# A change to a kernel

A Trainium2 kernel in Tile. Each change is traced through the code before it is run; then its result is given, and at the end why.

## The inputs

From the reference program:

~~~python
D_MODEL = 1024
BATCH = 1
SEQ = 2048
DEPTH = 1
N_META = 16
HEAD_DIM = 64
N_HEADS = D_MODEL // HEAD_DIM
N_KV_HEADS = N_HEADS // 4
GQA_GROUP = N_HEADS // N_KV_HEADS
WINDOW = 128
ATTN_BLOCK = 128
ROPE_THETA = 500000.0
ROPE_DIM = HEAD_DIM // 4
ML_HEADS = 4
ML_V_DIM = D_MODEL // ML_HEADS
ML_QK_DIM = ML_V_DIM // 2
ML_CHUNK = 64
CONV_WIDTH = 4
RMS_EPS = 1e-6
LN_EPS = 1e-6
NEG_BIG = -1e30
ATTN_WIDTH = N_HEADS * HEAD_DIM
KV_WIDTH = N_KV_HEADS * HEAD_DIM
ML_QK_WIDTH = ML_HEADS * ML_QK_DIM
ML_WIDTH = ML_HEADS * ML_V_DIM
SPLIT_SIZES = (ATTN_WIDTH, KV_WIDTH, KV_WIDTH, ATTN_WIDTH,
               2 * ML_QK_WIDTH, ML_WIDTH, ML_HEADS, ML_HEADS, ML_WIDTH, ML_WIDTH,
               D_MODEL, D_MODEL)
IN_WIDTH = sum(SPLIT_SIZES)
SPLIT_POINTS = tuple(int(c) for c in np.cumsum(SPLIT_SIZES)[:-1])
kernel_name = "hybrid_swa_sink_mlstm_gated_merge"
_drawn_inputs = setup_inputs
def setup_inputs(seed: int = 0) -> dict:
    key = jax.random.key(seed)
    ks = jax.random.split(key, 16)
    nrm = jax.random.normal
    x = nrm(ks[0], (BATCH, SEQ, D_MODEL), jnp.float32)
    meta_tokens = nrm(ks[1], (N_META, D_MODEL), jnp.float32)
    norm_pre = 1.0 + 0.01 * nrm(ks[2], (DEPTH, D_MODEL), jnp.float32)
    w_in = nrm(ks[3], (DEPTH, D_MODEL, IN_WIDTH), jnp.float32) * D_MODEL ** -0.5
    attn_sinks = 0.5 * nrm(ks[4], (DEPTH, N_HEADS), jnp.float32)
    conv_w = nrm(ks[5], (DEPTH, CONV_WIDTH, 2 * ML_QK_WIDTH), jnp.float32) * CONV_WIDTH ** -0.5
    conv_b = 0.01 * nrm(ks[6], (DEPTH, 2 * ML_QK_WIDTH), jnp.float32)
    i_bias = 0.1 * nrm(ks[7], (DEPTH, ML_HEADS), jnp.float32)
    f_bias = 3.0 + 3.0 * jax.random.uniform(ks[8], (DEPTH, ML_HEADS), jnp.float32)
    mlstm_gate_bias = jnp.concatenate([i_bias, f_bias], axis=-1)
    mlstm_head_norm = 1.0 + 0.01 * nrm(ks[9], (DEPTH, ML_WIDTH), jnp.float32)
    w_attn_out = nrm(ks[10], (DEPTH, ATTN_WIDTH, D_MODEL), jnp.float32) * ATTN_WIDTH ** -0.5
    w_mlstm_out = nrm(ks[11], (DEPTH, ML_WIDTH, D_MODEL), jnp.float32) * ML_WIDTH ** -0.5
    w_out = nrm(ks[12], (DEPTH, D_MODEL, D_MODEL), jnp.float32) * D_MODEL ** -0.5
    norm_post = 1.0 + 0.01 * nrm(ks[13], (DEPTH, D_MODEL), jnp.float32)
    return {"x": x, "meta_tokens": meta_tokens, "norm_pre": norm_pre, "w_in": w_in,
            "attn_sinks": attn_sinks, "conv_w": conv_w, "conv_b": conv_b,
            "mlstm_gate_bias": mlstm_gate_bias, "mlstm_head_norm": mlstm_head_norm,
            "w_attn_out": w_attn_out, "w_mlstm_out": w_mlstm_out, "w_out": w_out,
            "norm_post": norm_post}
def setup_inputs(seed=0):
    import zlib
    import numpy as np
    out = dict(_drawn_inputs(seed))
    spreads = {}
    factors = {'norm_pre': 3.849,
     'attn_sinks': 64.0,
     'conv_b': 64.0,
     'mlstm_head_norm': 51.111,
     'norm_post': 43.069}
    for name, (base, spread) in spreads.items():
        noise = np.random.default_rng([zlib.crc32(name.encode()), seed]).standard_normal(out[name].shape)
        drawn = base * np.exp(spread * noise) if base else spread * noise
        out[name] = __import__('jax').numpy.asarray(drawn.astype(out[name].dtype))
    for name, factor in factors.items():
        out[name] = (out[name] * factor).astype(out[name].dtype)
    return out
~~~

## The kernel

This version passes the check below. Parts that the changes do not touch are left out, as marked.

~~~python
from contextlib import ExitStack
import numpy as np
import concourse.bass as bass
import concourse.tile as tile
from concourse import mybir
from concourse._compat import with_exitstack
F32 = mybir.dt.float32
R = mybir.dt.float32r
BF = mybir.dt.bfloat16
I32 = mybir.dt.int32
AF = mybir.ActivationFunctionType
ALU = mybir.AluOpType
PSUM = bass.MemoryType.PSUM
DRAM = bass.MemoryType.DRAM
D = 1024
SEQ = 2048
NM = 16
KT = D // 128
NB = SEQ // 128
SB = 512
NH = 16
NG = 4
HD = 64
MH = 4
MV = 256
VW = MV + 2
EPS = 1e-6
HALF_BLOCKS = 8
# ... lines 29 to 32 left out
SBH = HALF_BLOCKS * 128 // SB
# ... lines 34 to 38 left out
SPLIT_LEAD = 2
C_Q, C_K, C_V, C_AZ, C_MQK, C_MV, C_I, C_F, C_O, C_MZ, C_GA, C_GM = (
# ... lines 41 to 43 left out
def _plan():
# ... lines 45 to 52 left out
    def fblock(tiles):
        plan.append(("F", tiles, sum((ft[t] for t in tiles), [])))
    def tg(g):
        cols = _r(C_Q + 256 * g, 256) + _r(C_K + 64 * g, 64) + _r(C_V + 64 * g, 64)
        if g == 0:
            cols += _r(C_I, 8)
        plan.append(("A", g, cols))
    def th(h):
# ... lines 61 to 77 stand in the diff
    tt, stt, ts = V.tensor_tensor, V.scalar_tensor_tensor, V.tensor_scalar
    def pool(name, bufs=1, space=None, es=ctx):
        kw = {} if space is None else {"space": space}
# ... lines 81 to 95 stand in the diff
    G.memset(mh_t, -0.5)
    ones_t = ctile("ones", [128, 128])
    V.memset(ones_t, 1.0)
    S.activation(ctile("act0", [128, 1]), ones_t[:, 0:1], AF.Square)
    def raw_loads(tiles, t0):
        for k in range(KT):
            nc.sync.dma_start(out=tiles[k], in_=xT[k, :, t0:t0 + SB])
    gpre_t = ctile("gpre", [128, KT])
    ident_t = ctile("ident", [128, 128])
    sink_t = ctile("sinks", [128, NH])
    negs_t = ctile("negs", [128, NH])
    cw_t = ctile("cw", [128, KT, 4])
    cb_t = ctile("cb", [128, KT])
    gb_t = ctile("gb", [128, 8])
    hn_t = ctile("hn", [128, KT])
# ... lines 111 to 114 left out
        for t, src in ((ident_t, ident), (rope_t, rope)):
            nc.sync.dma_start(out=t, in_=src)
    def late_consts():
        for t, src in ((sink_t, negs.partition_broadcast(128)), (bm_t, bmask), (sel_t, sel),
                       (gb_t, gbias.partition_broadcast(128)), (cw_t, cw), (cb_t, cb), (hn_t, hnorm)):
            nc.sync.dma_start(out=t, in_=src)
        ts(negs_t, sink_t, -1.0, None, ALU.mult)
    um_t = ctile("um", [128, 128])
    G.affine_select(um_t, ones_t, pattern=[[1, 128]], compare_op=ALU.is_gt, fill=0.0, base=0, channel_multiplier=-1)
    um_t = um_t.bitcast(I32)
    big_t = ctile("big", [128, 1])
    G.memset(big_t, BIG)
# ... lines 127 to 142 stand in the diff
            seq[0] += 1
# ... lines 144 to 152 stand in the diff
            his.append(hi)
            los.append(lo)
            if first:
                each(k, 1)
        return his, los
# ... lines 158 to 164 left out
    kcar = [ctile(f"kcar{g}", [128, 2, 128], R) for g in range(NG)]
    vcar = [ctile(f"vcar{g}", [128, 2, HD], R) for g in range(NG)]
    mcar = ctile("mcar", [1, MH])
    V.memset(mcar, 0.0)
# ... lines 169 to 175 stand in the diff
            kw = {} if bufs is None else {"bufs": bufs}
            return wk.tile(shape, dt, name=name, **kw)
        def meta_tokens():
            mss = wt("mss", [128, 2], bufs=1)
            for i in range(2):
                xs = stage.tile([128, SB], F32, name="xs")
# ... lines 182 to 190 left out
            mps = ps_p.tile([128, SB], F32, name="pj")
# ... lines 192 to 195 left out
        def meta_proj(wh, wl, c0, n, dst):
            ps = ps_a.tile([128, SB], F32, name="acc")
            i = 0
            for k in range(KT):
                for w in (wh[k], wl[k]):
                    T.matmul(ps[0:48, :n], lhsT=um[:, k, :], rhs=w[:, c0:c0 + n],
                             start=(i == 0), stop=(i == 2 * KT - 1))
                    i += 1
            tmp = stage.tile([128, SB], F32, name="xs")
            S.copy(tmp[:NM, :n], ps[32:32 + NM, :n])
            tt(dst, ps[0:NM, :n], tmp[:NM, :n], ALU.add)
        def apply_rope(view, pos, nh, p):
            c = rope_t[:p, pos:pos + 1, 0:16].broadcast_to([p, nh, 16])
            sn = rope_t[:p, pos:pos + 1, 16:24].broadcast_to([p, nh, 8])
            sp = rope_t[:p, pos:pos + 1, 24:32].broadcast_to([p, nh, 8])
            a = wt("ropa", [128, 6, 16], bufs=1)
            b = wt("ropb", [128, 6, 16], bufs=1)
            G.tensor_tensor(a[:p, :nh], view[:, :, 0:16], c, ALU.mult)
            G.tensor_tensor(b[:p, :nh, 0:8], view[:, :, 8:16], sn, ALU.mult)
            G.tensor_tensor(b[:p, :nh, 8:16], view[:, :, 0:8], sp, ALU.mult)
# ... lines 216 to 221 stand in the diff
        def slot():
            clock[0] += 1
            if queue and clock[0] >= clock[1] and clock[0] % SLOTS == CHAIN_PHASE:
                spawn(queue.pop(0))
                clock[1] = clock[0] + ATT_SLOTS
            for ch in list(active):
                if ch[0] <= clock[0]:
                    try:
                        ch[0] = clock[0] + next(ch[1])
                    except StopIteration:
                        active.remove(ch)
        def drain(all_=False):
            while queue or (all_ and active):
                slot()
        GTs = [None] * NHALF
        def gates(c, gt_raw, nb):
            n = nb * 4
            bi = gb_t[:, 0:4].rearrange("p (a h) -> p a h", a=1).broadcast_to([128, nb, 4])
            bf_ = gb_t[:, 4:8].rearrange("p (a h) -> p a h", a=1).broadcast_to([128, nb, 4])
            def gtile(nm):
# ... lines 242 to 248 stand in the diff
            tt(e, e, ff, ALU.min)
            S.activation(e, e, AF.Exp)
            ts(d, e, 2.0, None, ALU.add)
            V.reciprocal(d, d)
            tt(w, e, d, ALU.mult)
            tt(w2_, w, w, ALU.mult)
# ... lines 255 to 264 left out
            sc = stage.tile([128, SB], F32, name="xs")
            lr = sc[:n, 0:256]
            V.tensor_copy(lr, tr[:n, 0:256])
            X = stage.tile([128, SB], F32, name="xs").rearrange("p (a t) -> p a t", a=4)[:n]
# ... lines 269 to 274 left out
            t2 = ps_t.tile([128, SB], F32, name="tr")
# ... lines 276 to 286 left out
            t2 = ps_t.tile([128, SB], F32, name="tr")
# ... lines 288 to 300 left out
            t3 = ps_t.tile([128, SB], F32, name="tr")
# ... lines 302 to 314 left out
            kv = stage.tile([128, SB], F32, name="xs")[:NM, 0:200]
# ... lines 316 to 328 left out
        def attn_front(g, b, ps, rs=None):
            def put(dst, src):
                if rs is None:
                    S.copy(dst, src)
                else:
                    S.activation(dst, src, AF.Copy, scale=rs)
            qkv = wt("qkv", [128, 384], bufs=8)
            put(qkv[:, 0:320], ps[:, 0:320])
# ... lines 337 to 343 stand in the diff
            stt(vt[:, 1], ps[:, 320:384], 1.0 if rs is None else rs, f(vt)[:, 0], ALU.mult, ALU.subtract)
            return attn_block(g, b, qkv, vt, vp, last)
        def attn_block(g, b, qkv, vt, vp, last):
            tr = ps_t.tile([128, SB], F32, name="tr")
            for i in range(3):
                T.transpose(out=tr[:, 128 * i:128 * i + 128], in_=qkv[:, 128 * i:128 * i + 128], identity=ident_t)
# ... lines 350 to 359 left out
            if b > 0:
                src = f(kcar[g]) if b % HALF_BLOCKS == 0 else f(kring[0])[:, :, 144:272]
# ... lines 362 to 366 left out
            P = wt("P", [128, 4, 144], bufs=1)
            mn = wt("mn", [128, 16])
            c0 = 0 if b > 0 else 128
            for pr in range(2):
# ... lines 371 to 383 left out
                for pa in range(2):
                    S.activation(P[:, 2 * pa + pr], sp[:, pa, 128:272], AF.Exp, bias=mn[:, 2 * pr + pa:2 * pr + pa + 1],
                                 scale=-1.0, accum_out=mn[:, 4 + 2 * pr + pa:5 + 2 * pr + pa])
# ... lines 387 to 403 left out
            pc = wt("pc", [128, 2, 4, 128], R, bufs=1)
# ... lines 405 to 407 left out
            if b > 0:
                pp = wt("pp", [128, 2, 4, 128], R, bufs=1)
# ... lines 410 to 426 left out
            for i, (l, r) in enumerate(ops):
                T.matmul(acc, lhsT=l, rhs=r.rearrange("p s q -> p (s q)"), start=(i == 0), stop=(i == len(ops) - 1))
            bs = stage.tile([128, SB], F32, name="xs")[0:64]
            S.copy(bs, acc[64:128])
            ao = wt("ao", [128, 2, 128], bufs=1)
            aov = ao.rearrange("p a q -> p (a q)")
# ... lines 433 to 438 stand in the diff
            th = stage.tile([128, SB], F32, name="xs")
            S.activation(th[:, :n], acc[:, :n], AF.Tanh, scale=0.5)
            stt(dst, th[:, :n], 1.0, acc[:, :n], ALU.add, ALU.mult)
        def conv_sb(kind, h, ps, dst):
            tix = h if kind == "q" else 4 + h
            raw = wt("raw", [128, SB + 3], bufs=1)
            G.tensor_copy(raw[:, 0:3], halo[tix])
            S.copy(raw[:, 3:], ps)
            acc = stage.tile([128, SB], F32, name="xs")
            S.activation(acc, ps, AF.Identity, bias=cb_t[:, tix:tix + 1], scale=cw_t[:, tix, 3:4])
            G.tensor_copy(halo[tix], raw[:, SB:SB + 3])
            conv_silu(acc, raw, dst, tix, SB)
# ... lines 451 to 458 stand in the diff
            for i in range(2):
                T.transpose(out=tr[:, 32 * i:32 * i + NM], in_=qk[:, 128 * i:128 * i + 128],
                            identity=ident_t[:NM, :NM])
                V.tensor_copy(raw[:, i, 3:], tr[:, 32 * i:32 * i + NM])
                V.tensor_copy(halo[4 * i + h], raw[:, i, NM:NM + 3])
            acc = wt("caccm", [128, NM], bufs=1)
            S.activation(acc, raw[:, 1, 3:], AF.Identity, bias=cb_t[:, 4 + h:5 + h], scale=cw_t[:, 4 + h, 3:4])
            km = wt("kTm", [128, NM], bufs=1)
            conv_silu(acc, raw[:, 1], km, 4 + h, NM)
            kmeta[0] = km
        def mlstm_meta(h, wh, wl, GT):
            v1 = stage.tile([128, SB], F32, name="xs")[:NM, 0:MV + 1]
# ... lines 471 to 475 left out
            kw = stage.tile([128, SB], F32, name="xs")[:NM, 0:128]
# ... lines 477 to 492 left out
        def mlstm_block(h, b, j, ps, qT, kT, GT, mrep):
            v1 = wt("v1", [128, 2, VW], R, bufs=3)
# ... lines 495 to 501 left out
        def mlstm_chain(h, b, j, v1, tho, qT, kT, GT, mrep):
# ... lines 503 to 519 left out
            dws = wt("dws", [128, 2, 2, 128], R)
# ... lines 521 to 543 left out
            th = ps_t.tile([128, SB], F32, name="tr")
# ... lines 545 to 549 left out
        def token_scales(c, s):
            ss = wt("ss", [128, 2, 4])
            r0 = c * HALF_BLOCKS * 128 + s * SB
            rs = wt("rs", [128, 2, 4], bufs=4)
            rsn[s] = rs
            for i in range(4):
                for j in range(2):
                    xs = stage.tile([128, SB], F32, name="xs")
# ... lines 558 to 562 left out
        def raw_first():
            tiles = [wt("P", [128, 4, 144], bufs=1).rearrange("p s q -> p (s q)")]
            tiles += [wt("pmb", [128, 4, 128], bufs=1).rearrange("p s q -> p (s q)")]
            tiles += [wt("v1", [128, 2, VW], bufs=3).rearrange("p a n -> p (a n)") for _ in range(3)]
            tiles += [wt("qs", [128, 2, 2, 128], bufs=1).rearrange("p a b q -> p (a b q)")]
            tiles += [wt("dws", [128, 2, 2, 128]).rearrange("p a b q -> p (a b q)") for _ in range(2)]
            return [t[:, 0:SB] for t in tiles]
        ssum = [None]
        def unscaled(s, k):
            src = raw_x[s][k]
            un = units.tile([128, 2, SB], R, name="un")
# ... lines 574 to 576 left out
                sq = stage.tile([128, SB], F32, name="xs")
# ... lines 578 to 586 left out
        def first_scales():
            ps = ps_a.tile([128, SB], F32, name="acc")
            for i in range(4):
                T.matmul(ps[:, i:i + 1], lhsT=ssum[0][:, 128 * i:128 * i + 128], rhs=ones_t[:, 0:1],
                         start=True, stop=True)
            rs = wt("rs", [128, 2, 4], bufs=4)
# ... lines 593 to 609 stand in the diff
                            in_=rs[:, 1, i:i + 1].broadcast_to([128, 128]), identity=ident_t)
            us = []
            yield us
            for k in range(KT):
                if k in (3, 6):
# ... lines 615 to 620 stand in the diff
                else:
                    S.copy(un[:, 0], xs)
                (G if k in pool else V).tensor_tensor(un[:, 1], xs, f(un)[:, 0], ALU.subtract)
                us.append(un)
        def token_proj(us, o, wh, wl, w, ps=None):
            if ps is None:
                ps = ps_p.tile([128, SB], F32, name="pj")
# ... lines 628 to 636 left out
        def feat_proj(us, i, wh, wl):
            ps = ps_p.tile([128, SB], F32, name="pj")
            n = 0
            for k in range(KT):
                for a, ww in ((0, wh), (1, wh), (0, wl)):
# ... lines 642 to 644 left out
                    if n % SLOT == 0 and n < 3 * KT:
                        slot()
            return ps
        def evict_f(nm, ix, ps, c, s, qT, kT):
            if nm in "qk":
                conv_sb(nm, ix, ps, (qT if nm == "q" else kT)[:, s * SB:(s + 1) * SB])
                return
# ... lines 652 to 665 stand in the diff
            banks += [two[:, 0], two[:, 1]]
            for m in range(4 * KT):
                k, i = divmod(m, 4)
                if m == 23:
                    first_scales()
                for n, (a, ww) in enumerate(((0, wh), (0, wl), (1, wh))):
# ... lines 672 to 674 left out
        for c in range(NHALF):
            b0 = c * HALF_BLOCKS
            nb = HALF_BLOCKS + (1 if c == 0 else 0)
            gt_raw = wt("gtr", [128, HALF_BLOCKS + 1, 8], bufs=1)
            if c == 0:
                G.memset(gt_raw[:, 0, 0:4], -BIG)
                G.memset(gt_raw[:, 0, 4:8], BIG)
# ... lines 682 to 689 stand in the diff
                        T.matmul(warm[:, 0:128], lhsT=ones_t, rhs=ones_t, start=True, stop=True)
                    raw_x = [raw_first(), None]
                    u[0] = [None] * KT
                    def each(k, ph):
                        if ph == 0:
                            nc.sync.dma_start(out=raw_x[0][k], in_=xT[k, :, 0:SB])
                            if k == 0:
# ... lines 697 to 713 stand in the diff
                                mt = meta_tokens()
                                next(mt)
                                u[1] = [unscaled(1, k) for k in range(KT)]
                                for _ in token_scales(0, 1):
# ... lines 718 to 726 left out
                            rs = rsn[i // 4][:, 1, i % 4:i % 4 + 1]
                        else:
                            ps = token_proj(u[i // 4], (i % 4) * 128, wh, wl, w)
                        with (tc.high_priority(offset=60) if rs is not None else ExitStack()):
                            chains.append(attn_front(arg, b0 + i, ps, rs))
                            if arg == 0 and rs is not None:
                                S.activation(gt_raw[:, i + nb - HALF_BLOCKS, :], ps[:, 384:392], AF.Copy, scale=rs)
                            elif arg == 0:
                                V.tensor_copy(gt_raw[:, i + nb - HALF_BLOCKS, :], ps[:, 384:392])
                        if c == 0 and i == 6:
                            start(attn_meta(arg, wh, wl, gt_raw))
# ... lines 738 to 748 stand in the diff
                                late = None
                        elif late is not None:
                            r_ = next(late, None)
                            if u[1] is None:
                                u[1] = r_
                                next(late)
                            if i == 3:
                                late = None
                    if c == 0:
                        clock[1] = max(clock[1], clock[0] + 4)
# ... lines 759 to 764 stand in the diff
                    for i in range(HALF_BLOCKS):
                        mrep = max_rows(c, i + nb - HALF_BLOCKS, arg)
                        ps = token_proj(u[i // 4], (i % 4) * 128, wh, wl, w)
                        if c == 0 and i == 0:
                            start(mlstm_meta(arg, wh, wl, GTs[c]))
                        if c > 0 and i == 0:
                            split_state(arg)
# ... lines 772 to 791 stand in the diff
                            t0 = (c + 1) * HALF_BLOCKS * 128
                            if n == 0:
# ... lines 794 to 892 stand in the diff
    a = {k: np.asarray(v) for k, v in inputs.items()}
    x = a["x"][0]
    w_in = a["w_in"][0]
    r = {}
    r["x"] = x
    r["xT"] = x.T.reshape(KT, 128, SEQ)
    r["mx"] = a["meta_tokens"]
# ... lines 900 to 907 stand in the diff
    r["gbias"] = a["mlstm_gate_bias"][0]
    r["hnorm"] = a["mlstm_head_norm"][0].reshape(KT, 128).T
    r["gpost"] = a["norm_post"][0]
    inv = np.float32(500000.0) ** (-np.arange(0, 16, 2, dtype=np.float32) / np.float32(16))
    ang = np.arange(NM + SEQ, dtype=np.float32)[:, None] * inv[None, :].astype(np.float32)
    cos, sin = np.cos(ang), np.sin(ang)
# ... lines 914 to 923 left out
def kernel(**inputs):
# ... lines 925 to 928 left out
    for name, a in _layout(inputs).items():
        arrays[f"in_{name}"] = a
        args.append(nc.dram_tensor(f"in_{name}", a.shape, mybir.dt.from_np(a.dtype), kind="ExternalInput").ap())
    args.append(nc.dram_tensor("out_0_dram", (SEQ, D), F32, kind="ExternalOutput").ap())
# ... lines 933 to 936 left out
~~~

## The check

Each version is built for the chip and then run in the instruction-level simulator with its race detector on. The run must end, and the outputs must be finite and agree with the reference within bounds. A version can fail by a data race, a semaphore race, a deadlock, NaN or inf, wrong values, a read of memory that it has not written, or a refusal by the build. The simulator fills memory that was never written with NaN and refuses most reads of bytes that still belong to an earlier tile. Tile gives a tile its slot at its first write; tiles of one tag take their slots in the order in which the code first writes them, while other ready work may be reordered; a deadlock over slots is found when the kernel is built.

## Change 1, to the kernel above

~~~diff
--- before.py
+++ after.py
@@ -61,17 +61,15 @@
         plan.append(("M", h, _r(C_MV + MV * h, MV) + _r(C_O + MV * h, MV)))
     for i in range(4):
         tg(i)
-        fblock([("ga", i), ("q", i), ("k", i), ("ga", i + 4)])
+        fblock([("q", i), ("k", i)])
         th(i)
-        if i < 3:
-            fblock([("az", 2 * i), ("az", 2 * i + 1), ("mz", 2 * i), ("mz", 2 * i + 1)])
-    fblock([("az", 6), ("az", 7), ("mz", 6), ("mz", 7)])
-    fblock([("gm", i) for i in range(4)])
-    fblock([("gm", i) for i in range(4, 8)])
+        if i % 2:
+            fblock([("ga", 2 * i - 2 + j) for j in range(4)])
     return plan
 PLAN = _plan()
+MATS = ("az", "mz", "gm", "att", "hm", "out")
 @with_exitstack
-def hybrid_layer(ctx: ExitStack, tc: tile.TileContext, x, xT, mx, mxT, gpre, w_all, w2, negs, cw, cb,
+def hybrid_layer(ctx: ExitStack, tc: tile.TileContext, x, xT, mx, mxT, gpre, w_all, wq, negs, cw, cb,
                  gbias, hnorm, gpost, rope, ident, sel, bmask, out):
     nc = tc.nc
     V, S, G, T = nc.vector, nc.scalar, nc.gpsimd, nc.tensor
@@ -81,15 +79,17 @@
         return es.enter_context(tc.tile_pool(name=name, bufs=bufs, **kw))
     const = pool("const")
     dram = pool("dram", 1, DRAM)
-    units = pool("units", 16)
-    wp = pool("wp", 9)
-    stage = pool("stage", 4)
-    ps_p = pool("ps_p", 2, PSUM)
-    ps_s = pool("ps_s", 1, PSUM)
-    ps_t = pool("ps_t", 2, PSUM)
-    ps_a = pool("ps_a", 2, PSUM)
+    es1 = ExitStack()
+    mconst = pool("mconst", 1, None, es1)
+    units = pool("units", 16, None, es1)
+    wp = pool("wp", 9, None, es1)
+    stage = pool("stage", 4, None, es1)
+    ps_p = pool("ps_p", 2, PSUM, es1)
+    ps_s = pool("ps_s", 1, PSUM, es1)
+    ps_t = pool("ps_t", 2, PSUM, es1)
+    ps_a = pool("ps_a", 2, PSUM, es1)
     def ctile(name, shape, dt=F32):
-        return const.tile(shape, dt, name=name)
+        return (const if name in ("mhalf", "hn") else mconst).tile(shape, dt, name=name)
     def f(t):
         return t.bitcast(F32)
     mh_t = ctile("mhalf", [128, HALF_BLOCKS + 1])
@@ -127,16 +127,60 @@
     mr_d = dram.tile([NHALF, 4 * (HALF_BLOCKS + 1), 128], F32, name="mr_d")
     att_d = dram.tile([KT, 128, SEQ], F32, name="att_d")
     hm_d = dram.tile([KT, 128, SEQ], F32, name="hm_d")
-    gate_d = {n: dram.tile([KT, 128, SEQ], F32, name=f"{n}_d") for n in ("az", "mz", "ga", "gm")}
+    part_d = dram.tile([KT, 128, SEQ], F32, name="part_d")
+    uo_d = [[dram.tile([128, 4, SB], F32, name=f"uo{c}{i}_d") for i in range(8)] for c in range(SEQ // (2 * SB))]
+    gate_d = {n: dram.tile([KT, 128, SEQ], F32, name=f"{n}_d") for n in ("ga", "gm")}
+    sw_d = [[dram.tile([128, 4 * SB], F32, name=f"sw{m}{i}_d") for i in range(4)] for m in range(len(MATS))]
+    op_d = {(n, c): [dram.tile([128, 4, SB], F32, name=f"op_{n}{c}{i}_d") for i in range(7)]
+            for n in ("att", "hm", "mg") for c in range(SEQ // (2 * SB))}
+    def token_sums(c):
+        b00, b10, t2, t1, t3, b11, t4, n01 = uo_d[c]
+        def add(dst, src):
+            G.dma_start(out=dst, in_=src, accum_op=ALU.add, max_dma_last_dim=4096)
+        add(t1, n01)
+        add(t3, n01)
+        add(t2, b00)
+        yield
+        add(t2, n01)
+        yield
+        add(t4, t2)
+        yield
+    def weight_sums():
+        for a in range(0, len(MATS), 2):
+            pair = (a, a + 1)
+            def cp(dst, src):
+                nc.sync.dma_start(out=dst, in_=src)
+            def add(dst, src):
+                G.dma_start(out=dst, in_=src, accum_op=ALU.add, max_dma_last_dim=4096)
+            for m in pair:
+                cp(sw_d[m][2], wq[m, 0, 0])
+                cp(sw_d[m][0], wq[m, 1, 1])
+            yield
+            for m in pair:
+                add(sw_d[m][2], wq[m, 0, 1])
+                add(sw_d[m][0], wq[m, 0, 1])
+            yield
+            for m in pair:
+                cp(sw_d[m][1], sw_d[m][2])
+            yield
+            for m in pair:
+                add(sw_d[m][1], wq[m, 1, 1])
+            yield
+            for m in pair:
+                cp(sw_d[m][3], sw_d[m][1])
+            yield
+            for m in pair:
+                add(sw_d[m][3], wq[m, 1, 0])
+            yield
     seq = [0]
     extra = [None]
-    def load_w(src, off, w, p2=None, each=None, lead=SPLIT_LEAD):
+    def load_w(src, off, w, each=None, lead=SPLIT_LEAD):
         his, los = [], []
         first = each is not None
         for k in range(KT):
             if first:
                 each(k, 0)
-            if p2 is None and seq[0] % 5 >= 3:
+            if seq[0] % 5 >= 3:
                 raw = extra[0].tile([128, SB], F32, name="wraw2")
             else:
                 raw = wp.tile([128, SB], F32, name="wraw", bufs=3)
@@ -144,9 +188,8 @@
             with (ExitStack() if first else tc.high_priority(offset=DMA_LEAD)):
                 nc.sync.dma_start(out=raw[:, :w],
                               in_=src[off + k * 128 * w:off + (k + 1) * 128 * w].rearrange("(p n) -> p n", n=w))
-            own = p2 is not None and k < 2
-            hi = p2.tile([128, SB], R, name="whi2", bufs=4) if own else wp.tile([128, SB], R, name="whi")
-            lo = p2.tile([128, SB], R, name="wlo2", bufs=4) if own else wp.tile([128, SB], R, name="wlo")
+            hi = wp.tile([128, SB], R, name="whi")
+            lo = wp.tile([128, SB], R, name="wlo")
             with (ExitStack() if first else tc.high_priority(offset=lead)):
                 S.copy(hi[:, :w], raw[:, :w])
                 tt(lo[:, :w], raw[:, :w], f(hi)[:, :w], ALU.subtract)
@@ -169,7 +212,7 @@
     um = ctile("umeta", [128, KT, 48], R)
     G.memset(f(um), 0.0)
     ctx.enter_context(tc.manual_schedule(engines={mybir.EngineType.PE}))
-    with ExitStack() as es1:
+    with es1:
         wk = pool("wk", 2, None, es1)
         extra[0] = wk
         def wt(name, shape, dt=F32, bufs=None):
@@ -216,6 +259,8 @@
             G.tensor_tensor(view[:, :, 0:16], a[:p, :nh], b[:p, :nh], ALU.add)
         active = []
         queue = []
+        done = [0]
+        total = 0
         clock = [0, 0]
         def spawn(gen, delay=0):
             active.append([clock[0] + delay, gen])
@@ -242,7 +287,8 @@
                 return wt(nm, [128, 36], bufs=1)[:, :n]
             def v3(t):
                 return t.rearrange("p (a h) -> p a h", h=4)
-            li, ff, e, d, w, w2_, p_ = (gtile(x) for x in ("g_li", "g_f", "g_e", "g_d", "g_w", "g_w2", "g_p"))
+            li, ff, e, d, w, p_ = (gtile(x) for x in ("g_li", "g_f", "g_e", "g_d", "g_w", "g_p"))
+            w2_ = e
             tt(v3(li), gt_raw[:, :nb, 0:4], bi, ALU.add)
             tt(v3(ff), gt_raw[:, :nb, 4:8], bf_, ALU.add)
             ts(e, ff, -1.0, None, ALU.mult)
@@ -337,7 +383,7 @@
             put(qkv[:, 320:384], ps[:, 256:320])
             apply_rope(qkv.rearrange("p (h d) -> p h d", d=64), b, 6, 128)
             last = b % HALF_BLOCKS == HALF_BLOCKS - 1
-            vt = vcar[g] if last and b < NB - 1 else wt("vt", [128, 2, HD], R, bufs=8)
+            vt = vcar[g] if last and b < NB - 1 else wt("vt", [128, 2, HD], R, bufs=10)
             vp = vcar[g] if b % HALF_BLOCKS == 0 else vring[0]
             vring[0] = vt
             put(vt[:, 0], ps[:, 320:384])
@@ -433,6 +479,7 @@
             tt(aov[0:64], acc[0:64, 0:256], bs[0:64, 0:256], ALU.add)
             tt(aov[64:128], acc[0:64, 256:512], bs[0:64, 256:512], ALU.add)
             nc.sync.dma_start(out=att_d[2 * g:2 * g + 2, :, b * 128:b * 128 + 128].rearrange("a p t -> p a t"), in_=ao)
+            done[0] += 1
         def conv_silu(acc, raw, dst, tix, n):
             for i in range(3):
                 stt(acc[:, :n], raw[:, i:i + n], cw_t[:, tix, i:i + 1], acc[:, :n], ALU.mult, ALU.add)
@@ -451,8 +498,8 @@
         kmeta = [None]
         def conv_meta(h, wh, wl):
             qk = stage.tile([128, SB], F32, name="xs")[:NM, 0:256]
-            meta_proj(wh, wl, 128, 256, qk)
-            yield 4
+            meta_proj(wh, wl, 0, 256, qk)
+            yield 3
             tr = ps_t.tile([128, SB], F32, name="tr")
             raw = wt("rawm", [128, 2, NM + 3], bufs=1)
             G.memset(raw, 0.0)
@@ -593,17 +640,21 @@
             ts(rs[:, 0], ps[:, 0:4], 1.0 / D, EPS, ALU.mult, ALU.add)
             G.tensor_tensor(rs[:, 1], rs[:, 0], mh_t[:, 0:4], ALU.pow)
             rsn[0] = rs
-        def raw_tiles(t0):
+        def raw_tiles(t0, first=False):
             tiles = []
             for n in ("qT", "kT"):
                 t = wt(n, [128, HALF_BLOCKS * 128], bufs=1)
                 tiles += [t[:, 0:SB], t[:, SB:2 * SB]]
-            for n in ("pc", "pp"):
-                t = wt(n, [128, 2, 4, 128], bufs=1).rearrange("p a s q -> p a (s q)")
-                tiles += [t[:, 0], t[:, 1]]
+            if first:
+                for n in ("pc", "pp"):
+                    t = wt(n, [128, 2, 4, 128], bufs=1).rearrange("p a s q -> p a (s q)")
+                    tiles += [t[:, 0], t[:, 1]]
+            else:
+                tiles += [wt("v1", [128, 2, VW], bufs=3).rearrange("p a n -> p (a n)")[:, 0:SB] for _ in range(3)]
+                tiles += [wt("dws", [128, 2, 2, 128]).rearrange("p a b q -> p (a b q)")]
             raw_loads(tiles, t0)
             return tiles
-        def tokens(raw, rs, pool=(), dve=()):
+        def tokens(raw, rs, t0, pool=(), dve=()):
             pr = ps_a.tile([128, SB], F32, name="acc")
             for i in range(4):
                 T.transpose(out=pr[:, 128 * i:128 * i + 128],
@@ -615,6 +666,13 @@
                     yield
                 xs = raw[k]
                 stt(xs, xs, gpre_t[:, k:k + 1], pr, ALU.mult, ALU.mult)
+                c_, s_ = divmod(t0 // SB, 2)
+                for i in ((0, 3), (5, 4, 2))[s_] if s_ == k // 4 else (() if s_ else (1,)):
+                    nc.sync.dma_start(out=uo_d[c_][i][:, k % 4], in_=xs)
+                if s_ != k // 4:
+                    neg = stage.tile([128, SB], F32, name="xs")
+                    S.activation(neg, xs, AF.Copy, scale=-1.0)
+                    nc.sync.dma_start(out=uo_d[c_][7 if s_ else 6][:, k % 4], in_=neg)
                 un = units.tile([128, 2, SB], R, name="un")
                 if k in dve:
                     V.tensor_copy(un[:, 0], xs)
@@ -652,14 +710,13 @@
             t0 = c * HALF_BLOCKS * 128 + s * SB
             th = stage.tile([128, SB], F32, name="xs")
             S.activation(th, ps, AF.Tanh, scale=0.5)
-            if nm in ("az", "mz"):
-                stt(th, th, 1.0, ps, ALU.add, ALU.mult)
             nc.sync.dma_start(out=gate_d[nm][ix, :, t0:t0 + SB], in_=th)
         def start(gen):
             spawn(gen, next(gen))
         rsn = [None] * SBH
         u = [None, None]
         late = None
+        sums = weight_sums()
         def first_proj(us, wh, wl, w):
             banks = [ps_p.tile([128, SB], F32, name="pj") for _ in range(2)]
             two = ps_s.tile([128, 2, SB], F32, name="s")
@@ -682,8 +739,12 @@
             off = 0
             for pi, (kind, arg, cols) in enumerate(PLAN):
                 w = len(cols)
-                if kind == "A":
-                    drain()
+                if c or pi > 1:
+                    next(sums, None)
+                if pi in (4, 6, 8):
+                    if pi == 4:
+                        usums = token_sums(c)
+                    next(usums)
                 if c == 0 and pi == 0:
                     warm = ps_a.tile([128, SB], F32, name="acc")
                     for _ in range(9):
@@ -697,17 +758,19 @@
                                 nc.sync.dma_start(out=gpre_t, in_=gpre)
                         else:
                             u[0][k] = unscaled(0, k)
-                    wh, wl = load_w(w_all, off, w, None, each)
+                    wh, wl = load_w(w_all, off, w, each)
                 else:
                     wh, wl = load_w(w_all, off, w, lead=100 if c == 0 and pi == 1 else SPLIT_LEAD)
                 off += D * w
                 if c == 0 and pi == 0:
-                    raw_x[1] = raw_tiles(SB)
+                    raw_x[1] = raw_tiles(SB, True)
                     early_consts()
                 if kind == "A":
                     chains = []
                     for i in range(HALF_BLOCKS):
                         rs = None
+                        while len(queue) > HALF_BLOCKS - 1 - i or done[0] < total - HALF_BLOCKS + i:
+                            slot()
                         if c == 0 and arg == 0:
                             if i == 0:
                                 first_ps = first_proj(u[0], wh, wl, w)
@@ -738,11 +801,11 @@
                         slot()
                         if c == 0 and arg == 0 and i >= 3:
                             if i == 3:
-                                scaled = tokens(raw_x[0], rsn[0], dve=(0, 2, 4, 6))
+                                scaled = tokens(raw_x[0], rsn[0], 0, dve=(0, 2, 4, 6))
                                 u[0] = next(scaled)
                             next(scaled, None)
                             if i == 7:
-                                late = tokens(raw_x[1], rsn[1], pool=(1, 3, 5, 7))
+                                late = tokens(raw_x[1], rsn[1], SB, pool=(1, 3, 5, 7))
                                 u[1] = next(late)
                                 for _ in late:
                                     pass
@@ -759,6 +822,7 @@
                     if arg == 0:
                         spawn(gates(c, gt_raw, nb))
                     queue.extend(chains)
+                    total += len(chains)
                     if c + 1 < NHALF and arg in (1, 2):
                         spawn(token_scales(c + 1, arg - 1))
                 elif kind == "M":
@@ -772,20 +836,21 @@
                         spawn(mlstm_block(arg, b0 + i, i + nb - HALF_BLOCKS, ps, qT, kT, GTs[c], mrep))
                         slot()
                 else:
-                    if arg[1][0] == "q":
+                    hasq = arg[0][0] == "q"
+                    if hasq:
                         qT = wt("qT", [128, HALF_BLOCKS * 128], bufs=1)
                         kT = wt("kT", [128, HALF_BLOCKS * 128], bufs=1)
                     lastp = pi == len(PLAN) - 1
                     if not lastp and (c > 0 or pi > 1):
-                        order = [(i, s) for i in range(4) for s in range(SBH)]
+                        order = [(i, s) for i in range(len(arg)) for s in range(SBH)]
                     else:
-                        order = [(i, s) for s in range(SBH) for i in range(4)]
+                        order = [(i, s) for s in range(SBH) for i in range(len(arg))]
                     un = []
                     for n, (i, s) in enumerate(order):
                         nm, ix = arg[i]
+                        if c == 0 and n == 0 and hasq:
+                            start(conv_meta(arg[0][1], wh, wl))
                         ps = feat_proj(u[s], i, wh, wl)
-                        if c == 0 and n == 0 and arg[1][0] == "q":
-                            start(conv_meta(arg[1][1], wh, wl))
                         evict_f(nm, ix, ps, c, s, qT, kT)
                         slot()
                         if lastp and c + 1 < NHALF:
@@ -794,99 +859,216 @@
                                 raw = raw_tiles(t0)
                             elif i == 3:
                                 if s + 1 < SBH:
-                                    un = [list(tokens(raw, rsn[s]))[0], None]
+                                    un = [list(tokens(raw, rsn[s], t0))[0], None]
                                     raw = raw_tiles(t0 + SB)
                     if un:
                         u = un
-                        late = tokens(raw, rsn[1])
+                        late = tokens(raw, rsn[1], (c + 1) * HALF_BLOCKS * 128 + SB)
         drain(True)
-    p2 = pool("p2", 2)
-    gpost_t = p2.tile([128, D], F32, name="gpost", bufs=1)
-    nc.sync.dma_start(out=gpost_t, in_=gpost.partition_broadcast(128))
-    def split_unit(src):
-        un = units.tile([128, 2, SB], R, name="un")
-        S.copy(un[:, 0], src)
-        tt(un[:, 1], src, f(un)[:, 0], ALU.subtract)
-        return un
-    for s in range(SEQ // SB):
-        sl = slice(s * SB, (s + 1) * SB)
-        part = [None] * KT
-        mg = [None] * KT
-        for ph, (src, zn, gn) in enumerate(((att_d, "az", "ga"), (hm_d, "mz", "gm"))):
-            us = []
-            with (tc.high_priority(offset=150) if s == 0 and ph == 0 else ExitStack()):
-                for k in range(KT):
-                    early = s == 0 and ph == 0
-                    if early:
-                        a = p2.tile([128, SB], F32, name=f"part{k}", bufs=1)
-                    else:
-                        a = stage.tile([128, SB], F32, name="xs")
-                    nc.sync.dma_start(out=a, in_=src[k, :, sl])
-                    if early:
-                        if k % 2 == 0:
-                            zz = p2.tile([128, D], F32, name="y", bufs=4)
-                        z = zz[:, k % 2 * SB:(k % 2 + 1) * SB]
-                    else:
-                        z = p2.tile([128, SB], F32, name="zl", bufs=3)
-                    nc.sync.dma_start(out=z, in_=gate_d[zn][k, :, sl])
-                    if ph == 0:
-                        tt(a, a, z, ALU.mult)
-                    else:
-                        stt(a, a, hn_t[:, k:k + 1], z, ALU.mult, ALU.mult)
-                    us.append(split_unit(a))
-            for nb_ in range(2):
-                wh, wl = load_w(w2, (2 * ph + nb_) * D * SB, SB, p2)
-                for i in range(4):
-                    j = nb_ * 4 + i
-                    th = p2.tile([128, SB], F32, name="tl", bufs=3)
-                    nc.sync.dma_start(out=th, in_=gate_d[gn][j, :, sl])
-                    ps = ps_p.tile([128, SB], F32, name="pj")
-                    n = 0
-                    for k in range(KT):
-                        for a, ww in ((0, wh), (1, wh), (0, wl)):
-                            T.matmul(ps, lhsT=ww[k][:, 128 * i:128 * i + 128], rhs=us[k][:, a],
-                                     start=(n == 0), stop=(n == 3 * KT - 1))
-                            n += 1
-                    if ph == 0:
-                        part[j] = p2.tile([128, SB], F32, name=f"part{j}", bufs=1)
-                        stt(part[j], th, 1.0, ps, ALU.add, ALU.mult)
-                    else:
-                        stt(th, th, 1.0, ps, ALU.add, ALU.mult)
-                        tt(part[j], part[j], th, ALU.add)
-                        mg[j] = split_unit(part[j])
-        w_o = load_w(w2, 4 * D * SB, SB, p2)
-        ys, sss = [], []
-        for i in range(4):
-            ys.append(p2.tile([128, D], F32, name="y", bufs=4))
-            sss.append(p2.tile([128, 4], F32, name="yss", bufs=4))
-        for nb_ in range(2):
-            wh, wl = w_o if nb_ == 0 else load_w(w2, 5 * D * SB, SB, p2)
-            for i in range(4):
-                ps = ps_p.tile([128, SB], F32, name="pj")
-                n = 0
-                for k in range(KT):
-                    for a, ww in ((0, wh), (0, wl), (1, wh)):
-                        T.matmul(ps, lhsT=mg[k][:, a, 128 * i:128 * i + 128], rhs=ww[k],
-                                 start=(n == 0), stop=(n == 3 * KT - 1))
-                        n += 1
-                y, ss = ys[i], sss[i]
-                jk = p2.tile([128, SB], BF, name="jk2", bufs=1)
-                S.activation(jk, ps, AF.Square, accum_out=ss[:, nb_:nb_ + 1])
-                cs = slice(nb_ * SB, (nb_ + 1) * SB)
-                if nb_ == 0:
-                    tt(y[:, cs], ps, gpost_t[:, cs], ALU.mult)
-                    ts(ss[:, 2:3], ss[:, 0:1], 1.0 / D, 16.0 * EPS, ALU.mult, ALU.add)
-                    continue
-                r0 = s * SB + i * 128
-                xr = p2.tile([128, D], F32, name="xr")
-                nc.sync.dma_start(out=xr, in_=x[r0:r0 + 128, :])
-                ts(ss[:, 2:3], ss[:, 1:2], 1.0 / D, ss[:, 2:3], ALU.mult, ALU.add)
-                G.tensor_tensor(ss[:, 3:4], ss[:, 2:3], mh_t[:, 0:1], ALU.pow)
-                tt(y[:, cs], ps, gpost_t[:, cs], ALU.mult)
+    PRODS = (("P1", 0, "w00", "b00"), ("P2", 1, "w10", "b10"), ("P6", 0, "s2", "t2"), ("P5", 1, "s1", "t1"),
+             ("P7", 0, "s3", "t3"), ("P3", 1, "s4", "b11"), ("P4", 0, "w11", "t4"))
+    NP = len(PRODS)
+    NPAIR = SEQ // (2 * SB)
+    post = pool("post", 1)
+    res = pool("res", 1)
+    ring = pool("ring", 1)
+    ps_1 = pool("ps_1", 4, PSUM)
+    ps_0 = pool("ps_0", 4, PSUM)
+    SETS = [(n, c, ("u", c)) for c in range(NPAIR) for n in ("az", "mz", "gm")]
+    SETS += [(n, c, ("w", n)) for n in ("att", "hm", "out") for c in range(NPAIR)]
+    OPD = {"att": "att", "hm": "hm", "out": "mg"}
+    IDX = {"P1": 0, "P2": 1, "P6": 2, "P5": 3, "P7": 4, "P3": 5, "P4": 6}
+    def split(pl, nm, src, p, sign=1.0, bufs=None):
+        raw = src.pop(0)
+        op = pl.tile([128, 2, 2, SB], R, name=nm, **({} if bufs is None else {"bufs": bufs}))
+        if sign == 1.0:
+            S.copy(op[:, 0], raw)
+            tt(op[:, 1], raw, f(op)[:, 0], ALU.subtract)
+        else:
+            S.activation(op[:, 0], raw, AF.Copy, scale=sign)
+            stt(op[:, 1], raw, sign, f(op)[:, 0], ALU.mult, ALU.subtract)
+        return op
+    def weight_src(n, name):
+        m = MATS.index(n)
+        v = sw_d[m][int(name[1]) - 1] if name[0] == "s" else wq[m, int(name[1]), int(name[2])]
+        return v.rearrange("p (k n) -> p k n", k=4)
+    N = len(SETS) * NP
+    fetched, ready, resident = {}, {}, {}
+    def fetch(n):
+        u, i = divmod(n, NP)
+        nm, c, key = SETS[u]
+        w_src = weight_src(nm, PRODS[i][2])
+        b_src = (uo_d[c] if key[0] == "u" else op_d[OPD[nm], c])[i]
+        srcs = [w_src, b_src] if key[0] == "u" else [b_src, w_src]
+        if u and SETS[u - 1][2] == key:
+            srcs.pop()
+        fetched[n] = []
+        for src in srcs:
+            for p in range(2):
+                raw = ring.tile([128, 2, SB], F32, name="raw", bufs=4)
+                nc.sync.dma_start(out=raw, in_=src[:, 2 * p:2 * p + 2])
+                fetched[n].append(raw)
+    def prep(n):
+        u, i = divmod(n, NP)
+        raws = fetched.pop(n)
+        st = [split(ring, "st", raws, p, bufs=4) for p in range(2)]
+        if raws:
+            sign = -1.0 if SETS[u][2][0] == "u" and PRODS[i][0] == "P6" else 1.0
+            resident[i] = [split(res, f"r{i}{p}", raws, p, sign) for p in range(2)]
+        ready[n] = (st, resident[i])
+    banks = [[None] * 4, [None] * 4]
+    e1, e2, e5 = [None] * 4, [None] * 4, [None] * 4
+    keep, ysum, gpost_t = {}, {}, []
+    def etile():
+        return post.tile([128, SB], F32, name="e", bufs=8)
+    def ld(src):
+        t = post.tile([128, SB], F32, name="ld", bufs=3)
+        nc.sync.dma_start(out=t, in_=src)
+        return t
+    def kept(nh, sh, g):
+        if nh == sh:
+            t = post.tile([128, SB], F32, name="b22" if nh else "b11", bufs=4)
+            keep[nh, g] = t
+        else:
+            t = post.tile([128, SB], F32, name="bt", bufs=2)
+        return t
+    def store(dst, t):
+        nc.sync.dma_start(out=dst, in_=t)
+    def operands(on, c, nh, sh, g, b):
+        d = op_d[on, c]
+        if (nh, sh) == (0, 0):
+            store(d[IDX["P1"]][:, g], b)
+        elif (nh, sh) == (1, 1):
+            store(d[IDX["P3"]][:, g], b)
+        elif (nh, sh) == (0, 1):
+            b11, b22 = keep[0, g], keep[1, g]
+            tt(b11, b11, b, ALU.subtract)
+            store(d[IDX["P5"]][:, g], b11)
+            tt(b, b22, b, ALU.subtract)
+            store(d[IDX["P7"]][:, g], b)
+            stt(b22, b11, -1.0, b22, ALU.mult, ALU.subtract)
+            store(d[IDX["P6"]][:, g], b22)
+        else:
+            store(d[IDX["P2"]][:, g], b)
+            t2 = keep[1, g]
+            stt(t2, t2, -1.0, b, ALU.mult, ALU.subtract)
+            store(d[IDX["P4"]][:, g], t2)
+    def finish_rows(c, sh, i, y):
+        ss = ysum.pop((sh, i))
+        r0 = (2 * c + sh) * SB + i * 128
+        ts(ss[:, 2:3], ss[:, 0:1], 1.0 / D, 16.0 * EPS, ALU.mult, ALU.add)
+        ts(ss[:, 2:3], ss[:, 1:2], 1.0 / D, ss[:, 2:3], ALU.mult, ALU.add)
+        G.tensor_tensor(ss[:, 3:4], ss[:, 2:3], mh_t[:, 0:1], ALU.pow)
+        for nh in range(2):
+            cs = slice(nh * SB, (nh + 1) * SB)
+            xr = ld(x[r0:r0 + 128, cs])
+            stt(y[nh], y[nh], ss[:, 3:4], xr, ALU.mult, ALU.add)
+            store(out[r0:r0 + 128, cs], y[nh])
+    def quarter(nm, c, nh, sh, g, bank, e):
+        j = 4 * nh + g
+        t0 = (2 * c + sh) * SB
+        sl = slice(t0, t0 + SB)
+        if nm == "out":
+            y = kept(nh, sh, g)
+            if (sh, g) not in ysum:
+                ysum[sh, g] = post.tile([128, 4], F32, name="yss", bufs=8)
+            ss = ysum[sh, g]
+            if not gpost_t:
                 for j in range(2):
-                    cs = slice(j * SB, (j + 1) * SB)
-                    stt(y[:, cs], y[:, cs], ss[:, 3:4], xr[:, cs], ALU.mult, ALU.add)
-                    nc.sync.dma_start(out=out[r0:r0 + 128, cs], in_=y[:, cs])
+                    t = post.tile([128, SB], F32, name="th", bufs=2)
+                    nc.sync.dma_start(out=t, in_=gpost[j * SB:(j + 1) * SB].partition_broadcast(128))
+                    gpost_t.append(t)
+                S.activation(gpost_t[1], gpost_t[1], AF.Copy, scale=-1.0)
+            if e is None:
+                S.activation(etile(), bank, AF.Square, accum_out=ss[:, nh:nh + 1])
+                tt(y, bank, gpost_t[nh], ALU.mult)
+            else:
+                tt(y, bank, e, ALU.add)
+                S.activation(e, y, AF.Square, accum_out=ss[:, nh:nh + 1])
+                tt(y, y, gpost_t[nh], ALU.mult)
+            if nh != sh:
+                finish_rows(c, sh, g, [y, keep[1, g]] if nh == 0 else [keep[0, g], y])
+            return
+        if e is not None:
+            tt(e, bank, e, ALU.add)
+        v = bank if e is None else e
+        if nm == "gm":
+            th = post.tile([128, SB], F32, name="th", bufs=2)
+            S.activation(th, v, AF.Tanh, scale=-0.5 if nh else 0.5)
+            store(gate_d["gm"][j, :, sl], th)
+        elif nm in ("az", "mz"):
+            a = ld((att_d if nm == "az" else hm_d)[j, :, sl])
+            th = post.tile([128, SB], F32, name="th", bufs=2)
+            S.activation(th, v, AF.Tanh, scale=0.5)
+            stt(th, th, -1.0 if nh else 1.0, v, ALU.add, ALU.mult)
+            b = kept(nh, sh, g)
+            if nm == "az":
+                tt(b, a, th, ALU.mult)
+            else:
+                stt(b, a, hn_t[:, j:j + 1], th, ALU.mult, ALU.mult)
+            operands("att" if nm == "az" else "hm", c, nh, sh, g, b)
+        elif nm == "att":
+            th = ld(gate_d["ga"][j, :, sl])
+            b = post.tile([128, SB], F32, name="bt", bufs=2)
+            stt(b, th, 1.0, v, ALU.add, ALU.mult)
+            store(part_d[j, :, sl], b)
+        else:
+            th, pt = ld(gate_d["gm"][j, :, sl]), ld(part_d[j, :, sl])
+            b = kept(nh, sh, g)
+            stt(th, th, 1.0, v, ALU.add, ALU.mult)
+            if nh:
+                stt(b, pt, -1.0, th, ALU.mult, ALU.subtract)
+            else:
+                tt(b, pt, th, ALU.add)
+            operands("mg", c, nh, sh, g, b)
+    with tc.high_priority(offset=300):
+        for n in range(2):
+            fetch(n)
+        prep(0)
+    for n in range(N):
+        u, i = divmod(n, NP)
+        nm, c, key = SETS[u]
+        name, bset = PRODS[i][0], (PRODS[i][1] + u) % 2
+        if n + 2 < N:
+            fetch(n + 2)
+        if n + 1 < N:
+            with (tc.high_priority(offset=200) if n == 0 else ExitStack()):
+                prep(n + 1)
+        fresh = name in ("P1", "P2", "P5")
+        if name in ("P1", "P2"):
+            banks[bset] = [(ps_1 if bset else ps_0).tile([128, SB], F32, name="x") for _ in range(4)]
+        st, rs_ = ready.pop(n)
+        ow, ob = (st, rs_) if key[0] == "u" else (rs_, st)
+        order_ = [(p, g, kk) for p in range(2) for g in range(4) for kk in range(2)]
+        if n == N - 1:
+            order_ = [(p, g, kk) for g in range(4) for p in range(2) for kk in range(2)]
+        for p, g, kk in order_:
+            for m, (a, b) in enumerate(((0, 0), (0, 1), (1, 0))):
+                if nm == "out":
+                    l, r = ob[p][:, a, kk, 128 * g:128 * g + 128], ow[p][:, b, kk]
+                else:
+                    l, r = ow[p][:, a, kk, 128 * g:128 * g + 128], ob[p][:, b, kk]
+                T.matmul(banks[bset][g], lhsT=l, rhs=r, start=(fresh and p == 0 and kk == 0 and m == 0),
+                         stop=(p == 1 and kk == 1 and m == 2), skip_group_check=True)
+        for g in range(4):
+            bk = banks[bset][g]
+            if name == "P1":
+                e1[g] = etile()
+                S.copy(e1[g], bk)
+            elif name == "P2":
+                quarter(nm, c, 0, 0, g, bk, e1[g])
+            elif name == "P6":
+                e2[g] = etile()
+                S.copy(e2[g], bk)
+            elif name == "P5":
+                e5[g] = etile()
+                S.copy(e5[g], bk)
+            elif name == "P7":
+                quarter(nm, c, 1, 1, g, bk, e5[g])
+            elif name == "P3":
+                quarter(nm, c, 0, 1, g, bk, e2[g])
+            else:
+                quarter(nm, c, 1, 0, g, bk, None)
 def _pack(w, cols):
     return np.ascontiguousarray(w[:, cols]).reshape(-1)
 def _layout(inputs):
@@ -900,8 +1082,8 @@
     r["mxT"] = a["meta_tokens"].T.reshape(KT, 128, NM).transpose(1, 0, 2)
     r["gpre"] = a["norm_pre"][0].reshape(KT, 128).T
     r["w_all"] = np.concatenate([_pack(w_in, cols) for _, _, cols in PLAN])
-    r["w2"] = np.concatenate([_pack(a[n][0], slice(i * SB, (i + 1) * SB))
-                              for n in ("w_attn_out", "w_mlstm_out", "w_out") for i in range(2)])
+    mats = [w_in[:, c:c + D] for c in (C_AZ, C_MZ, C_GM)] + [a[n][0] for n in ("w_attn_out", "w_mlstm_out", "w_out")]
+    r["wq"] = np.stack([m.reshape(2, 4, 128, 2, SB).transpose(0, 3, 2, 1, 4).reshape(2, 2, 128, 4 * SB) for m in mats])
     r["negs"] = a["attn_sinks"][0]
     r["cw"] = a["conv_w"][0].T.reshape(KT, 128, 4).transpose(1, 0, 2)
     r["cb"] = a["conv_b"][0].reshape(KT, 128).T
~~~

### Trace

1. Hunks, in order.
- `_plan`: az, mz and gm leave phase 1. F blocks become q/k, plus ga after i = 1 and i = 3.
- Pools: everything but `const` and `dram` moves into `es1`; only `mhalf` and `hn` stay in `const`.
- New DRAM tiles `uo_d`, `sw_d`, `op_d`, `part_d`, with accumulating DMAs in `token_sums` and `weight_sums`.
- `load_w` loses `p2`.
- `gates`: `w2_ = e`.
- `vt` goes to 10 buffers; `done`/`total` gate the attention chains.
- `conv_meta`: columns 0:256, `yield 3`, started before `feat_proj`.
- `raw_tiles` borrows `v1` and `dws`; `tokens` stores operands.
- Phase 2 becomes a seven-product scheme per pair of token slices, in `post`, `res`, `ring`, `ps_0`, `ps_1`.
- `_layout`: `wq`.

2. Plan. Entries are A0 0, F 1, M 2, A 3, F 4, M 5, Fga 6, A 7, F 8, M 9, A 10, F 11, M 12, Fga 13. `pi in (4, 6, 8)` resumes `token_sums` three times, matching its three yields. `next(sums, None)` runs 12 times at c = 0 and 14 at c = 1, against 18 yields. Every sum is issued.

3. Weights. `wq[m, kh, nh]` comes from `transpose(0, 3, 2, 1, 4)`. The sums are s1 = w11+w01, s3 = w00+w01, s2 = s3+w11, s4 = s2+w10. With A = W transposed and its second row negated, the Winograd factors are −s1, −s2, s3, s4. Outputs with nh = 1 therefore come out negated.

4. Token sums. For s_ = 0, k < 4, tiles 0 and 3 get b00; for k ≥ 4, tile 1 gets b10 and tile 6 gets −b10. For s_ = 1, k < 4, tile 7 gets −b01; for k ≥ 4, tiles 5, 4, 2 get b11. After the adds: t1 = b00−b01, t3 = b11−b01, t2 = b00+b11−b01, t4 = t2−b10. Every tile's four columns are written before `pi == 4`: for c = 0 inside A0, for c = 1 in the last F block of c = 0 and by `late` at i ≤ 3. Are the accumulates ordered? `dram.tile` accesses are tracked, and gpsimd issues the adds, as the Trainium skill's DMA page requires for accumulate.

5. Bank walk, u = 0. P1 starts set 0, copied to e1. P2 starts set 1; `quarter(0,0)` = P1+P2. P6 adds to set 0, copied to e2. P5 restarts set 1, copied to e5. P7 adds to set 0, plus e5 gives (1,1). P3 adds to set 1, plus e2 gives (0,1). P4 adds to set 0 and gives (1,0). P6 needs −t2: the u sets use `sign = -1.0` on the resident. P5 is (−s1)(−t1) and P4 enters with plus, since both row and subtraction change sign. All four agree.

6. Accumulation bits. `start` holds for the first matmul of P1, P2 and P5 in each bank. Later products omit it on a full 128×512 output, where the PSUM page says set bits accumulate. Each bank holds one group, and eviction is a tracked access of the same tile. For u = 1 the sets swap, so its P1 uses set 1, finished at P3. 4+4 banks fill PSUM after `es1` closes.

7. Signs. gm: `scale=-0.5 if nh`, correct. az/mz: (tanh(v/2)−1)·v with v = −c gives (1+tanh)·c. att stores a negated part for nh = 1; hm forms −pt−th, positive. out: `gpost_t[1]` is negated and squares lose the sign.

8. `operands`. At (0,1): b11−b12 goes to P5, b22−b12 to P7, −(b11−b12)−b22 = −T2 to P6. At (1,0): T2−b21 goes to P4. The minus needed for P6 is stored, and w sets use sign 1. Operand rows j = 4·nh+g match the contraction halves.

9. Read before write in DRAM? `fetch(n + 2)` is coded before `quarter(n)`. att c0 is u = 6, written at u = 0; hm c0 is u = 8, written at u = 1; out c1 is u = 11, mg written at u = 9. A full set separates each writer from its fetch. gm gates (u = 2, 5) precede hm, and part (6, 7) precedes hm.

10. Slots, phase 2. raw: 4; a fetch with resident takes 4, and its successor waits for `prep`, which needs only earlier data. st: 4, two per product. e: 8, e5 reusing e1 after P2. b11 and b22: 4 each, ended by P4. th in out is held by two gpost halves, and out takes no other th. ysum: 8 live of 8. No cycle.

11. Space, phase 2. res 14×8192 = 114688; ring 4×4096+4×8192 = 49152; post 16384+6144+16384+4096+4096 = 47104, plus yss at most 1024; const two small tiles, at most 256. Sum 212224 bytes. The SBUF page's usable space is about 208 KiB, about 212,800. It fits by about 600, provided the left-out constants go through `ctile`.

12. `qkv` and `vt`. At front i, `len(queue) <= 7 - i` means that i+1 old chains have begun, so their qkv transposes are coded: 7−i unspawned + i + 1 = 8. For vt: outstanding 8−i, plus one predecessor, plus i, plus 1 = 10. Both match exactly. `slot()` always advances the clock, so the loop ends.

13. `conv_meta` writes `halo`, and `conv_sb` for q now follows the first `feat_proj`. Do three slots fall inside it? SLOT is not printed. In the first F block the old order gave one slot after ga plus those of the q projection, with `yield 4`; new `yield 3` drops the one after ga, so the same phase holds there if the former was exact. Columns 0:256 match q, k.

14. Gates: F now has four projections instead of eight before M reads `GTs[c]`. The generator's yields are left out, as are the readers of `e` after `tt(w2_, w, w, ALU.mult)`. e has been consumed by `tt(w, e, d, ...)`, and nothing printed shows a later read.

15. `raw_tiles` at pi = 13 takes `v1` three times and `dws` once. `v1` is taken by `mlstm_block`; the last block is spawned before F begins. `dws` is taken inside `mlstm_chain`. With two slots, one straggling chain can use the other slot; a second straggler would wait until one of the two slots is free. The first `feat_proj` plus its `slot()` pass before the take. The yield counts are left out, so this remains a risk rather than a fault.

16. Legality. VectorE instructions in `quarter` have one PSUM input; gpsimd pow reads SBUF; DMA touches only SBUF and DRAM; matmul operands are both R. Borrowed slices are 512 wide: 516 cut to SB, and 2·2·128.

17. Weighing: the algebra, signs, DRAM order and slots close. What remains open is deadlock over `dws`, then timing of gates and halo, then the tight space. The riskiest new access is the P6 accumulation onto P1's banks, closed by `fresh = name in ("P1", "P2", "P5")`. A pass is the forecast.

Verdict before the run: it passes the check (chance of passing: 72 in 100).

### Result

The version passed the check. It also gave the right result on a Trainium2 chip.

## Why change 1 passed

A near version read memory that it had not written, or went out of bounds:

~~~text
RuntimeError: Attempt to read data for sbuf tensor halo0_205 (id: 34) accessed memory that's uninitialized
~~~

From that version to this one:

~~~diff
--- before.py
+++ after.py
@@ -137,5 +137,5 @@
         b00, b10, t2, t1, t3, b11, t4, n01 = uo_d[c]
         def add(dst, src):
-            G.dma_start(out=dst, in_=src, accum_op=ALU.add)
+            G.dma_start(out=dst, in_=src, accum_op=ALU.add, max_dma_last_dim=4096)
         add(t1, n01)
         add(t3, n01)
@@ -500,5 +500,5 @@
             qk = stage.tile([128, SB], F32, name="xs")[:NM, 0:256]
             meta_proj(wh, wl, 0, 256, qk)
-            yield 4
+            yield 3
             tr = ps_t.tile([128, SB], F32, name="tr")
             raw = wt("rawm", [128, 2, NM + 3], bufs=1)
@@ -849,7 +849,7 @@
                     for n, (i, s) in enumerate(order):
                         nm, ix = arg[i]
-                        ps = feat_proj(u[s], i, wh, wl)
                         if c == 0 and n == 0 and hasq:
                             start(conv_meta(arg[0][1], wh, wl))
+                        ps = feat_proj(u[s], i, wh, wl)
                         evict_f(nm, ix, ps, c, s, qT, kT)
                         slot()
~~~

`conv_sb` reads `halo[tix]` before writing it, and on the first token slice only `conv_meta` fills it, after its yield: `V.tensor_copy(halo[4 * i + h], ...)`. Tile tracks reads and writes in code order, so the generator must resume before the q eviction. That rule comes from the code and the message.

F blocks with q used to begin with ga. In the first of them, after `start(conv_meta(...))` came ga's eviction, one `slot()`, and then the slots inside the q projection. With q first, the old placement runs `evict_f` directly after `start`, with no `slot()` between. The near version does this: `halo0_205` is read uninitialized at h = 0, tix = 0.

Here `start` precedes `feat_proj`, whose inner `slot()` calls resume the generator, and `yield 3` replaces `yield 4`. SLOT is not printed. However, the earlier passing kernel met `yield 4` in its first F block with one slot after ga, so the q projection had to supply at least three. Three meets `yield 3`, and no further yield stands before the halo copies. The near diff's `max_dma_last_dim` edit does not touch halo.

The product scheme holds because P1, P2 and P5 alone carry `start`, and the signs, DRAM order and slot counts agree.

The trace in hindsight. The forecast was right. Step 13 reached the deciding place and, by comparing `yield 4` with `yield 3`, nearly closed it. It held back with "if the former was exact", but exactness is not needed: the old pass requires at least three inner slots.

Step 15 is false in "takes `v1` three times and `dws` once". `raw_tiles` is called twice in that last block, for `t0` and `t0 + SB`, so it takes `v1` six times and `dws` twice.

Step 14 rested on left-out yields and readers of `e`, step 15 on left-out yields, and step 11 on left-out constants. The pass settles that the `dws` wait does not deadlock, that the gates and halo arrive in time, and that the build fits.

To carry over. When tiles are removed from the front of an interleaved loop, recount the `slot()` calls between starting a delayed generator and the first reader of what it writes after its yield.
